# A change to a kernel

A Trainium2 kernel in raw Bass. Each change is traced through the code before it is run; then its result is given, and at the end why.

## The inputs

From the reference program:

~~~python
D_MODEL = 1024
BATCH = 1
SEQ = 256
DEPTH = 1
MEM_LEN = 256
MOBA_HEADS = 8
MOBA_HEAD_DIM = 64
MOBA_BLOCK = 256
MOBA_TOPK = 3
MOBA_Q_CHUNK = 32
RET_HEADS = 4
RET_QK_DIM = 128
RET_V_DIM = 128
RET_CHUNK = 128
ROPE_BASE = 10000.0
MEM_HEADS = 4
MEM_HEAD_DIM = 128
REL_BUCKETS = 32
REL_MAX_DIST = 2048
D_FF = 2816
CONV_WIDTH = 3
EPS = 1e-6
NEG_INF = -1e30
MOBA_W = MOBA_HEADS * MOBA_HEAD_DIM
RET_QK_W = RET_HEADS * RET_QK_DIM
RET_V_W = RET_HEADS * RET_V_DIM
MEM_W = MEM_HEADS * MEM_HEAD_DIM
IN_SIZES = (MOBA_W, MOBA_W, MOBA_W, RET_QK_W, RET_QK_W, RET_V_W, RET_V_W, MEM_W, D_MODEL, D_MODEL, D_MODEL)
IN_SPLIT_AT = tuple(int(s) for s in np.cumsum(IN_SIZES)[:-1])
D_IN = int(sum(IN_SIZES))
DEPTH_2 = 2
CHUNK = 64
RMS_EPS = 1e-6
M_HEADS = 4
M_HEAD_DIM = D_MODEL // 4
M_WIDTH = M_HEADS * M_HEAD_DIM
CONV_K = 4
P_GROUPS = 4
P_WINDOWS = (2, 4, 8, 16)
P_GROUP_DIM = D_MODEL // 4
P_WIDTH = P_GROUPS * P_GROUP_DIM
A_OUT_IN = M_WIDTH + P_WIDTH
C_HEADS = 8
def setup_inputs(seed=0):
    out = dict(first_inputs(seed))
    for name, value in second_inputs(seed + 1).items():
        if name != "x":
            out[name + "_2"] = value
    return out
def setup_inputs(seed=0):
    import zlib
    import numpy as np
    out = dict(_drawn_inputs(seed))
    spreads = {}
    factors = {'g_mix': 2.688,
     'ret_gn_gain': 5.795,
     'g_mem': 8.0,
     'g_ffn': 2.864,
     'conv_b': 2.73,
     'a_conv_b_2': 4.038,
     'a_head_norm_g_2': 7.662,
     'a_skip_2': 8.0,
     'c_norm_g_2': 8.0,
     'c_q_norm_g_2': 8.0,
     'c_kv_norm_g_2': 8.0,
     'c_qn_g_2': 8.0,
     'c_kn_g_2': 8.0}
    for name, (base, spread) in spreads.items():
        noise = np.random.default_rng([zlib.crc32(name.encode()), seed]).standard_normal(out[name].shape)
        drawn = base * np.exp(spread * noise) if base else spread * noise
        out[name] = jnp.asarray(drawn.astype(out[name].dtype))
    for name, factor in factors.items():
        out[name] = (out[name] * factor).astype(out[name].dtype)
    return out
~~~

## The kernel

This version passes the check below. Parts that the changes do not touch are left out, as marked.

~~~python
from contextlib import ExitStack
import numpy as np
import concourse.bass as bass
from concourse import mybir
F32 = mybir.dt.float32
F32R = mybir.dt.float32r
I32 = mybir.dt.int32
ALU = mybir.AluOpType
ACT = mybir.ActivationFunctionType
AX = mybir.AxisListType.X
P = 128
D = 1024
S = 256
T = S // P
KB = D // P
PIECE = 2048
RING = 3
EPS = 1e-6
SEED = float(0x5f3759df - (1 << 30) - (1 << 22))
NEG = -1e30
FF = 2816
FB = FF // P
# ... lines 23 to 28 stand in the diff
    ("wout", 4, 2, "res"), ("up", 22, 22, "dve"), ("down", 11, 2, "res"),
    ("xp", 4, 2, "dve"), ("zp", 4, 4, "dve"), ("pool", 1, 4, "dve"), ("xm", 4, 4, "dve"),
    ("om", 4, 2, "act"), ("zm", 4, 4, "dve"), ("wv", 1, 2, "act"), ("wq", 1, 4, "act"),
    ("wk", 1, 4, "act"), ("aout", 8, 2, "res"),
    ("cu", 4, 2, "act"), ("ukv", 2, 4, "act"), ("uq", 3, 3, "act"), ("cz", 4, 2, "dve"),
# ... lines 34 to 37 left out
def plan():
# ... lines 39 to 41 left out
    for name, np_, nc_, owner in PHASES:
        first[name] = (at, len(chunks))
        for c in range(nc_):
# ... lines 45 to 49 left out
            elif name in ("down", "aout", "cout"):
                end, inside = at + np_ - 1, False
            elif name in CROSSED:
# ... lines 53 to 60 left out
def p0(name):
    return FIRST[name][0]
def c0(name):
    return FIRST[name][1]
# ... lines 65 to 103 left out
LATE_SPLIT = (p0("up"), p0("xp") - 1, p0("xp"), p0("xp") + 1, p0("cu") - 1, p0("cu"), p0("cu") + 1)
PARTED = p0("cu") + 3
JOBS = [head_at(n) for n in range(MOBA0, MEM0 + MEM_H)]
def job(kind, h):
    return JOBS.index((kind, h))
SMAX = [j for j in range(len(JOBS)) if JOBS[j][0] != "ret"]
TURNED = [j for j in range(len(JOBS)) if JOBS[j][0] != "moba" or JOBS[j][1] % 2 == 0]
def program(nc, ins, out):
    ctx = ExitStack()
    with ctx:
        def sb(name, shape, dt=F32):
            return ctx.enter_context(nc.sbuf_tensor(name, shape, dt))
        def sem(name):
            return ctx.enter_context(nc.semaphore(name))
        def overlay(size, *groups):
            made = []
            for group in groups:
                with ExitStack() as own:
                    made.append([own.enter_context(nc.sbuf_tensor(*g)) for g in group])
            sb(f"overlay_{groups[0][0][0]}", [P, size // 4], F32)
            return made
# ... lines 125 to 140 stand in the diff
         [cz, qn_c, qp_c, kn_c, v_c, kpe, cu, cqhi, cqlo], [_7, _8, _9, _10, _11, _12, ohi, olo]] = overlay(
            57344,
            [("tok", [P, 14, T, 512], F32)],
            [("hthi", [P, FB, S], F32R), ("htlo", [P, FB, S], F32R),
             ("gbuf", [P, 2, 2, S], F32), ("ubuf", [P, 2, 2, S], F32), ("gfin", [P, D], F32)],
            [("ybhi", [P, KB, S], F32R), ("yblo", [P, KB, S], F32R), ("om", [P, T, D], F32),
             ("xmhi", [P, KB, S], F32R), ("xmlo", [P, KB, S], F32R), ("zm", [P, KB, S], F32),
             ("xc", [P, KB, S], F32)],
            [("f1", [P, PIECE], F32), ("f2", [P, PIECE], F32), ("f3", [P, PIECE], F32),
             ("q_ml", [P, KB, S], F32), ("k_ml", [P, KB, S], F32)],
            [("f4", [P, PIECE], F32), ("f5", [P, PIECE], F32), ("f6", [P, PIECE], F32),
             ("wsum_p", [P, 2, 2, PAD + S], F32), ("f20", [P, PIECE - 4 * (PAD + S)], F32), ("zp", [P, KB, S], F32),
             ("xpc", [P, KB, PAD + S], F32), ("wsum", [P, 2, 2, PAD + S], F32)],
# ... lines 154 to 160 left out
        [[xn], [qk_t, prob]] = overlay(
# ... lines 162 to 164 left out
        [[bias, decay, rcos, rsin, onehot, brows], [dm, icnt, _21, mtri, mmla, invf, _13, rows, csin, ccos, ang, kpr]] = overlay(
# ... lines 166 to 168 left out
            [("dm", [P, ML_H, TRI], F32), ("icnt", [P, 4, POOL_W], F32), ("under_mtri", [P, 448], F32),
             ("mtri", [P, S], F32), ("mmla", [P, TRI], F32),
             ("invf", [P, 32], F32), ("under_rows", [P, ML_H, P], F32),
# ... lines 172 to 183 left out
        rrow = sb("rrow", [P, S])
# ... lines 185 to 191 left out
        wgate = sb("wgate", [P, KB, 8])
        wghi = sb("wghi", [P, KB, 8], F32R)
        wglo = sb("wglo", [P, KB, 8], F32R)
# ... lines 195 to 198 left out
        qss = sb("qss", [P, T, MLA_H])
        kpss = sb("kpss", [P, T])
        rqk = sb("rqk", [P, 2, T, MLA_H])
        pe_k2 = pe_t[:, :, :].rearrange("p a (b m) -> p a b m", b=2)
        def pe_k(h):
# ... lines 204 to 210 stand in the diff
        s_lo = sem("lo_ready")
        s_mm = sem("piece_multiplied")
        s_part = sem("chunk_in_piece_multiplied")
        s_emptied = {"act": sem("chunk_emptied_by_act"), "dve": sem("chunk_emptied_by_dve"),
                     "res": sem("residual_added")}
        s_res = s_emptied["res"]
# ... lines 217 to 258 left out
        s_ot, s_ohi, s_olo, s_cz, s_co, s_out = (sem(n) for n in (
            "mla_o_turned", "mla_o_hi", "mla_o_lo", "mla_z_multiplied", "mla_out_multiplied", "out_ready"))
        s_lpt, s_kz = sem("mla_pe_turned"), sem("mla_pe_zeroed")
        s_lt, s_ltq, s_ltp, s_ls, s_lse, s_lx, s_lp, s_lpe, s_lo_, s_ln = (sem(n) for n in (
            "mla_turned", "mla_qk_copied", "mla_pe_copied", "mla_scored", "mla_biased", "mla_probs",
# ... lines 264 to 269 stand in the diff
        s_md = sem("max_rows_moved")
        s_mskip = sem("ml_skip_scaled")
        s_memset = sem("memset")
        s_store = sem("out_stored")
        rows_out = nc.dram_tensor("bias_row", (MOBA_H, TRI), F32, kind="Internal").ap()
        m_rows = nc.dram_tensor("max_rows", (ML_H, S), F32, kind="Internal").ap()
# ... lines 276 to 280 left out
        def wait_chunk(eng, c):
            _, _, piece, part = CHUNKS[c]
            if part is None:
                eng.wait_ge(s_mm, piece + 1)
            else:
                eng.wait_ge(s_part, part)
        def chunk_free(eng, c):
            if c >= 0:
                eng.wait_ge(s_emptied[CHUNKS[c][0]], CHUNKS[c][1])
        FOUR = [c0(name) + n for name in ("pool", "wq", "wk") for n in (2, 3)]
        def bank(c, t=0):
            return G[2 * (c % 2) + (1 if c in FOUR else t)]
# ... lines 293 to 295 left out
        DEST = {"yr": (x1hi, x1lo, 4), "ym": (x0hi, x0lo, 4), "merged": (x0hi, x0lo, 0),
                "ffn": (x1hi, x1lo, 0), "ml": (x0hi, x0lo, 0), "mla": (x0hi, x0lo, 0),
# ... lines 298 to 328 left out
        def out_bank(t, h):
            return G[2 * ((c0("cz") + t) % 2) + h]
# ... lines 331 to 335 left out
        def rs_col(name, t):
            n = 2 * SUMS.index(name) + t
            return rstd[:, n:n + 1]
        block = ctx.enter_context(nc.Block())
        @block.sync
        def _(sp):
            def memory(n):
                sp.dma_start(memt[:, 2 * n:2 * n + 2, :].rearrange("p k s -> p (k s)"),
                             ins["memt"][:, n * 2 * S:n * 2 * S + 2 * S]).then_inc(s_memt[n], 16)
# ... lines 345 to 365 left out
            sp.dma_start(xt[:, 0:4, :].rearrange("p k s -> p (k s)"), ins["xt"][:, 0:4 * S]).then_inc(s_xt[0], 16)
            next_piece(4)
            sp.dma_start(xt[:, 4:8, :].rearrange("p k s -> p (k s)"), ins["xt"][:, 4 * S:8 * S]).then_inc(s_xt[1], 16)
# ... lines 369 to 386 left out
        def _(pe):
            mm = nc.tensor.matmul
            def passes(o, xh, xl, wh, wl, start, stop):
                mm(o, xh, wh, start=start, stop=False)
                mm(o, xh, wl, start=False, stop=False)
                return mm(o, xl, wh, start=False, stop=stop)
            def passes_t(o, xh, xl, wh, wl, start, stop):
                mm(o, wh, xh, start=start, stop=False)
                mm(o, wh, xl, start=False, stop=False)
                return mm(o, wl, xh, start=False, stop=stop)
            def piece_ready(p):
                pe.wait_ge(s_lo, p + 1)
            def tokens_piece(p, xh, xl, kbs, banks, width, first, last, mid=None):
                r = p % RING
                for t in range(T):
                    ts = slice(t * P, t * P + P)
                    for j, kb in enumerate(kbs):
                        ws = slice(j * width, (j + 1) * width)
                        i = passes(banks[t][:, 0:width], xh[:, kb, ts], xl[:, kb, ts],
                                   whi[:, r, ws], wlo[:, r, ws],
                                   first and j == 0, last and j == len(kbs) - 1)
                    if t == 0 and mid:
                        mid()
                return i
            def channels_block(r, xh, xl, kbs, off, stride, o):
                for j, kb in enumerate(kbs):
# ... lines 413 to 418 stand in the diff
                for i in which:
                    for t in ts:
                        if name in ("ffn", "mla"):
                            wait_residual(pe, TURNED_FROM[name], i // 2, t)
                        if name == "ml":
# ... lines 424 to 429 left out
                    if name == "merged":
                        chunk_free(pe, c0("br") + 4 + i // 2)
                    if name == "ckv":
                        chunk_free(pe, c0("cu"))
                    if name == "cq":
                        chunk_free(pe, c0("cu") + 1)
                    if base + i >= 1:
                        pe.wait_ge(s_tlo, base + i if name in ("yr", "ym") else base)
                    if name == "mla":
                        pe.wait_ge(s_mya, ML_H)
# ... lines 440 to 448 left out
            def row_tile(n):
                pe.wait_ge(s_diag, n)
                for t in range(T):
                    i = mm(A[0][:, t * P:t * P + P], ones[:, :], junk[:, t * P:t * P + P], start=True, stop=True)
                i.then_inc(s_rm, 1)
            def crossed_channels(p, name, i_):
                c = c0(name) + i_ % 2
                if i_ < 2:
                    chunk_free(pe, c - 2)
                r = p % RING
                for b in range(4):
                    for j in range(4):
                        kb = 4 * (i_ // 2) + j
                        ws = slice(j * 512 + b * P, j * 512 + b * P + P)
                        i = passes_t(bank(c, b // 2)[:, b % 2 * S:b % 2 * S + S], x0hi[:, kb, :], x0lo[:, kb, :],
                                     whi[:, r, ws], wlo[:, r, ws], kb == 0 and b % 2 == 0, kb == KB - 1 and b % 2 == 1)
                return i
            def crossed_piece(p, name, i_, width, mid=None):
                c = c0(name) + i_ % 2
                if i_ < 2:
                    chunk_free(pe, c - 2)
                r = p % RING
                for t in range(T):
                    ts = slice(t * P, t * P + P)
                    for j in range(4):
                        kb = 4 * (i_ // 2) + j
                        ws = slice(j * width, j * width + width)
                        i = passes(bank(c, t)[:, 0:width], x0hi[:, kb, ts], x0lo[:, kb, ts],
                                   whi[:, r, ws], wlo[:, r, ws], kb == 0, kb == KB - 1)
# ... lines 478 to 482 left out
            def k_major(p, name, i_, h, t, src, first, last):
                ts = slice(t * P, t * P + P)
                for j, (xh, xl, kb) in enumerate(src):
                    ws = slice(j * D + h * 512, j * D + h * 512 + 512)
                    i = passes(bank(c0(name) + h, t)[:, :], xh[:, kb, ts], xl[:, kb, ts],
                               whi[:, p % RING, ws], wlo[:, p % RING, ws], first and j == 0, last and j == 1)
# ... lines 489 to 498 left out
            def last_two(p, name, i_):
# ... lines 500 to 508 left out
                i.then_inc(s_mm, 1)
                turn("ml" if name == "down" else "mla", (0, 1))
                for t in range(T):
                    i = k_major(p + 1, name, i_ + 1, 1, t, b, False, True)
                    i.then_inc(*((s_kt, 1) if t == 0 else (s_mm, 1)))
            def first_two_up(p):
# ... lines 515 to 527 left out
                for n in range(2):
# ... lines 529 to 532 left out
                    i.then_inc(s_mm, 1)
            def half_block(p, n, b, kb):
                r = (p + n) % RING
                ws = slice(b * P + kb * 2 * P, b * P + kb * 2 * P + P)
# ... lines 537 to 627 left out
            def head_weigh(p):
# ... lines 629 to 645 left out
                else:
                    pe.wait_ge(s_jpe, SMAX.index(j) + 1)
# ... lines 648 to 655 left out
            def rel_rows():
# ... lines 657 to 659 left out
                mm(A[3][0:MOBA_H, 0:TRI], relb[0:33, :], onehot[0:33, :], start=True, stop=True).then_inc(s_rb, 1)
# ... lines 661 to 666 left out
            def gate_shift():
                pe.wait_ge(s_gg, 1)
                mm(A[1][0:4, S:2 * S], ident[0:8, 4:8], rows[0:8, 0, :], start=True, stop=True).then_inc(s_gt, 1)
# ... lines 670 to 694 left out
            def ml_step(p):
# ... lines 696 to 698 left out
                pe.wait_ge(s_mp, min(e, ML_H))
# ... lines 700 to 783 left out
            def z_unit(e, mid=None):
# ... lines 785 to 792 left out
                for j in range(4):
# ... lines 794 to 796 left out
                    ws = slice(j * 512, j * 512 + 512)
                    i = passes(bank(c, t)[:, :], x0hi[:, kb, ts], x0lo[:, kb, ts], whi[:, p % RING, ws],
                               wlo[:, p % RING, ws], kb == 0, kb == KB - 1)
                if t == 1:
                    i.then_inc(s_mm, 1)
            def out_unit(e, mid=None):
# ... lines 803 to 810 left out
                for h in range(2):
                    if h and mid:
                        mid()
                    for j in range(2):
                        kb = 2 * i_ + j
                        ws = slice(j * D + h * 512, j * D + h * 512 + 512)
# ... lines 817 to 820 left out
                if t == 1 and i_ < 3:
                    i.then_inc(s_mm, 1)
# ... lines 823 to 847 left out
            def first_pieces():
                for p in range(4):
                    o = [bank(p // 2, t) for t in range(T)]
                    for half in range(2):
# ... lines 852 to 856 left out
                        for t, kb, ws in order_:
                            mm(o[t][:, :], x1hi[:, kb, t * P:t * P + P], whi[:, p % RING, ws], start=kb == 0, stop=False)
                        pe.wait_ge(s_lo if half else s_lo0, p + 1)
                        for t, kb, ws in order_:
                            mm(o[t][:, :], x1hi[:, kb, t * P:t * P + P], wlo[:, p % RING, ws], start=False, stop=False)
                        pe.wait_ge(s_inlo, pair + 1)
                        for t, kb, ws in order_:
                            i = mm(o[t][:, :], x1lo[:, kb, t * P:t * P + P], whi[:, p % RING, ws], start=False,
                                   stop=kb == KB - 1)
                    i.then_inc(s_mm, 1)
            keep_awake()
            first_pieces()
            for p in range(4, Z0):
# ... lines 870 to 895 left out
                if p in (p0("up") + 1, p0("down") + 10, p0("aout") + 7):
                    continue
# ... lines 898 to 905 left out
                elif name in CROSSED:
# ... lines 907 to 909 left out
                elif (name, i_) == ("up", 0):
                    first_two_up(p)
                    continue
                elif (name, i_) in (("down", 9), ("aout", 6)):
                    last_two(p, name, i_)
                    continue
                elif name in ("memkv", "qkv", "z", "om"):
                    xh, xl = (x1hi, x1lo) if name == "memkv" else (x0hi, x0lo)
                    c = c0(name) + i_ // 2
                    if i_ % 2 == 0:
                        chunk_free(pe, c - 2)
                    i = tokens_piece(p, xh, xl, range(4 * (i_ % 2), 4 * (i_ % 2) + 4),
                                     (bank(c, 0), bank(c, 1)), 512, i_ % 2 == 0, i_ % 2 == 1)
                elif name == "br":
# ... lines 924 to 926 left out
                            pe.wait_ge(s_yalo, 4)
                        else:
                            pe.wait_ge(s_tlo, sum(fills(("yr", "ym")[i_ // 2 - 1])[:2]))
                    chunk_free(pe, c - 2)
                    xh, xl = (x0hi, x0lo) if i_ >= 4 else (x1hi, x1lo)
# ... lines 932 to 937 stand in the diff
                    chunk_free(pe, c - (4 if name == "xm" and i_ < 2 else 2))
                    for b in range(2):
                        i = channels_block(r, xh, xl, range(KB), b * P, 2 * P,
                                           bank(c)[:, b * S:b * S + S])
                elif name in ("down", "aout"):
                    c = c0(name)
                    src = k_source(name, i_)
                    for h in range(2):
                        if i_ == 0:
                            chunk_free(pe, c - 2 + h)
                        for t in range(T):
                            i = k_major(p, name, i_, h, t, src, i_ == 0, False)
                elif name in ("pool", "wq", "wk"):
                    for g in range(4):
                        c = c0(name) + g
                        chunk_free(pe, c - (2 if g < 2 and name != "wk" else 4))
                        if name == "pool":
                            pe.wait_ge(s_mixlo, g + 1)
                            xh, xl = x1hi, x1lo
                        else:
                            pe.wait_ge(s_xclo, 4)
                            xh, xl = x1hi, x1lo
                        for d in range(2):
                            i = channels_block(r, xh, xl, (2 * g, 2 * g + 1), g * 512 + d * P, S,
                                               bank(c)[:, d * S:d * S + S])
# ... lines 963 to 968 left out
                elif name == "wv":
                    pe.wait_ge(s_xmlo, 4)
                    for pair in range(2):
                        c = c0(name) + pair
                        chunk_free(pe, c - 2)
                        for t in range(T):
                            for h in (2 * pair, 2 * pair + 1):
                                for j in range(2):
                                    ws = slice(h * 512 + j * S, h * 512 + j * S + S)
                                    o = bank(c, t)[:, (h % 2) * S:(h % 2) * S + S]
                                    ts = slice(t * P, t * P + P)
                                    i = passes(o, xmhi[:, 2 * h + j, ts], xmlo[:, 2 * h + j, ts],
                                               whi[:, r, ws], wlo[:, r, ws], j == 0, j == 1)
                        if pair == 0:
                            i.then_inc(s_part, 1)
                elif name == "uq":
                    c = c0(name) + i_
                    chunk_free(pe, c - 2)
                    for t in range(T):
                        ts = slice(t * P, t * P + P)
                        for j in range(3):
                            ws = slice(j * 512, j * 512 + 512)
                            i = passes(bank(c, t)[:, :], cqhi[:, 2 + j, ts], cqlo[:, 2 + j, ts],
                                       whi[:, r, ws], wlo[:, r, ws], j == 0, j == 2)
                elif name == "ukv":
                    for n in range(2):
                        c = c0(name) + 2 * i_ + n
                        chunk_free(pe, c - 2)
                        for t in range(T):
                            ts = slice(t * P, t * P + P)
                            for j in range(2):
                                ws = slice(j * D + n * 512, j * D + n * 512 + 512)
                                i = passes(bank(c, t)[:, :], cqhi[:, j, ts], cqlo[:, j, ts],
                                           whi[:, r, ws], wlo[:, r, ws], j == 0, j == 1)
                        if n == 0:
                            i.then_inc(s_part, 1)
                i.then_inc(s_mm, 1)
            mla_tail()
        @block.scalar
        def _(act):
# ... lines 1009 to 1013 left out
            def split(p):
# ... lines 1015 to 1017 left out
                if p >= RING:
                    act.wait_ge(s_mm, p - RING + 1)
                nc.scalar.copy(whi[:, p % RING, :], raw[:, p % RING, :]).then_inc(s_hi, 1)
# ... lines 1021 to 1040 left out
            def square(name, h, t):
# ... lines 1042 to 1047 left out
                dst = xn[:, t, c] if name in ("ffn", "mla") else sq[:, int(name == "ml"), t, h, :]
# ... lines 1049 to 1051 left out
            def row_copy(n):
                act.wait_ge(s_rm, n)
                nc.scalar.copy(rrow[:, :], A[0][:, 0:S]).then_inc(s_rrow, 1)
# ... lines 1055 to 1113 left out
            def split_half(p, h):
                r = p % RING
                act.wait_ge(s_piece[r] if h or p >= 2 else s_half_piece[p], 16 * (p // RING + 1))
                if p >= RING:
                    act.wait_ge(s_mm, p - RING + 1)
                nc.scalar.copy(whi[:, r, h * D:h * D + D], raw[:, r, h * D:h * D + D])\
                    .then_inc(s_hi if h else s_hi0, 1)
            def turn_hi(name, which):
                base, _, kbs = fills(name)
                hi, _, d0 = DEST[name]
                act.wait_ge(s_mm, FREE[name])
                for i in which:
                    if i == 2 and name in FREE_2:
                        act.wait_ge(s_mm, FREE_2[name])
# ... lines 1128 to 1138 left out
            def rel_copy():
                act.wait_ge(s_rb, 1)
                nc.scalar.copy(brows[0:MOBA_H, :], A[3][0:MOBA_H, 0:TRI]).then_inc(s_rbs, 1)
# ... lines 1142 to 1146 left out
            def head_act(p):
                if head_at(p - 2) and head_at(p - 2)[0] != "ret":
# ... lines 1149 to 1152 left out
                    nc.scalar.copy(prob_t[:, n % 2, 0:w], A[2][:, 0:w]).then_inc(s_jpe, 1)
                if head_at(p - 3) and head_at(p - 3)[0] == "moba" and head_at(p - 3)[1] % 2:
                    h = head_at(p - 3)[1]
                    act.wait_ge(s_yo, h // 2 + 1)
                    act.wait_ge(s_mm, p0("qkv"))
                    nc.scalar.copy(x1hi[:, h // 2, :], A[3][:, 0:S]).then_inc(s_yahi, 1)
# ... lines 1159 to 1176 left out
            def ml_act(p):
# ... lines 1178 to 1188 left out
                for h in {3: (0,), 4: (1,), 5: (2, 3)}.get(e, ()):
                    act.wait_ge(s_mya, h + 1)
                    act.wait_ge(s_mm, p0("aout"))
# ... lines 1192 to 1200 left out
            def xc_act(p):
# ... lines 1202 to 1210 left out
                if 0 <= i < 4:
                    act.wait_ge(s_silu, i + 1)
                    if i == 0:
                        act.wait_ge(s_mm, p0("xm"))
# ... lines 1215 to 1258 left out
            def z_tanh(n):
                act.wait_ge(s_csqr, 4)
                act.wait_ge(s_mm, Z0 + 2 * n + 2)
# ... lines 1262 to 1265 left out
            def mla_o_hi(h):
                act.wait_ge(s_ot, h + 1)
                if h == 0:
                    act.wait_ge(s_mm, Z0)
                nc.scalar.activation(ohi[:, h, :], A[0][:, 0:S], ACT.Copy, scale=0.5).then_inc(s_ohi, 1)
            def mla_pe_copies(k):
                act.wait_ge(s_lpt, k + 1)
                src = A[2 if k == 1 else 3]
                nc.scalar.copy(pe_q[:, k, 0:S], src[:, 0:S])
                nc.scalar.copy(pe_k(2 * k)[0:64, :], src[0:64, S:2 * S])
                nc.scalar.copy(pe_k(2 * k + 1)[64:128, :], src[64:128, S:2 * S]).then_inc(s_ltp, 1)
            def mla_tail():
# ... lines 1278 to 1281 left out
                for e in range(14):
# ... lines 1283 to 1286 left out
                    if 2 <= e < MLA_H + 2:
                        act.wait_ge(s_lp, e - 1)
                        nc.scalar.copy(prob_t[:, e % 2, 0:TRI], A[2][:, 0:TRI]).then_inc(s_lpe, 1)
# ... lines 1290 to 1304 left out
            def empty(p, late):
                for c, (owner, number, end, part) in enumerate(CHUNKS):
                    if end != p:
                        continue
                    name = [n for n, *_ in PHASES if c0(n) <= c][-1]
                    if late != (name in ("up", "xm", "zp", "zm")):
                        continue
# ... lines 1312 to 1316 left out
                    if name in ("up", "xm", "zp", "zm"):
                        chunk_free(act, c)
                    if name in ("memkv", "qkv", "z"):
                        slot = {"memkv": (8, 9), "qkv": range(8), "z": (10, 11, 12, 13, 1, 2)}[name][n]
                        if (name, n) == ("qkv", GR):
                            for t in range(T):
                                i = nc.scalar.activation(tok[:, 11, t, :], bank(c, t)[:, :], ACT.Tanh,
                                                         scale=hrstd[:, HALF["mix"], t:t + 1])
                            i.then_inc(s_tanh, 1)
                            continue
                        if n == 0 and name != "z":
                            act.wait_ge(s_rs, RS[{"memkv": "mem", "qkv": "mix"}[name]])
                        if name == "z" and n == 1:
                            chunk_free(act, c0("qkv") + GR)
# ... lines 1331 to 1334 left out
                        for t in range(T):
                            if name == "z":
                                done = nc.scalar.activation(tok[:, slot, t, :], bank(c, t)[:, :], ACT.Tanh,
                                                            scale=hrstd[:, HALF["mix"], t:t + 1])
                            else:
                                done = nc.scalar.activation(tok[:, slot, t, :], bank(c, t)[:, :], ACT.Copy,
                                                            scale=rs_col("mem" if name == "memkv" else "mix", t))
                    elif name == "up":
                        kind, i = n % 2, n // 2
# ... lines 1344 to 1349 stand in the diff
                                                     bias=pcol("conv_b", blk), scale=pcol("conv_w", 88 + blk))
                        o.then_inc(s_cv, 1)
                    elif name == "xm":
                        for b in range(2):
                            blk = 2 * n + b
                            nc.scalar.activation(xc[:, blk, :], prob[:, n % 2, b * S:b * S + S], ACT.Identity,
                                                 bias=pcol("a_conv_b", blk), scale=pcol("a_conv_w", 24 + blk))
                        nc.scalar.copy(xmhi[:, 2 * n:2 * n + 2, :].rearrange("p k s -> p (k s)"),
                                       prob[:, n % 2, :]).then_inc(s_cv, 1)
                    elif name in ("zp", "zm"):
                        dst, z = prob_t, (zp if name == "zp" else zm)
                        if n >= 2:
                            act.wait_ge(s_zd, (0 if name == "zp" else 4) + n - 1)
                        nc.scalar.activation(dst[:, n % 2, :],
                                             z[:, 2 * n:2 * n + 2, :].rearrange("p k s -> p (k s)"),
                                             ACT.Tanh, scale=0.5).then_inc(s_tanh, 1)
                    elif name == "om":
# ... lines 1367 to 1369 left out
                        for t in range(T):
                            done = nc.scalar.activation(om[:, t, n * 512:n * 512 + 512], bank(c, t)[:, :],
                                                        ACT.Tanh, scale=hrstd[:, HALF["ml"], t:t + 1])
                    elif name == "wv":
                        for t in range(T):
                            done = nc.scalar.copy(v_ml[:, t, 2 * n:2 * n + 2, 0:S],
                                                  bank(c, t)[:, :].rearrange("p (h d) -> p h d", d=S))
                    elif name in ("wq", "wk"):
                        dst = (q_ml if name == "wq" else k_ml)[:, 2 * n:2 * n + 2, :]
                        if name == "wq" and n == 0:
                            act.wait_ge(s_mm, p0("wv") + 1)
                        done = nc.scalar.activation(dst.rearrange("p k s -> p (k s)"), bank(c)[:, :],
                                                    ACT.Copy, scale=1.0 if name == "wq" else 1.0 / 16)
                    elif name == "cu":
# ... lines 1384 to 1386 left out
                        for t in range(T):
                            done = nc.scalar.activation(cu[:, t, a:a + CUW[n]], bank(c, t)[:, 0:CUW[n]],
                                                        ACT.Copy, scale=rs_col("mla", t))
                    elif name == "uq":
                        if n == 0:
                            act.wait_ge(s_rs, RS["cq"])
                        dst = (qp_c[:, :, :, :], qn_c[:, :, 0:4, :], qn_c[:, :, 4:8, :])[n]
                        for t in range(T):
                            done = nc.scalar.activation(dst[:, t].rearrange("p h d -> p (h d)"), bank(c, t)[:, :],
                                                        ACT.Copy, scale=rs_col("cq", t))
                    elif name == "ukv":
                        if n == 0:
                            act.wait_ge(s_rs, RS["ckv"])
                        dst = (kn_c, kn_c, v_c, v_c)[n][:, :, 4 * (n % 2):4 * (n % 2) + 4, :]
                        for t in range(T):
                            done = nc.scalar.activation(dst[:, t].rearrange("p h d -> p (h d)"), bank(c, t)[:, :],
                                                        ACT.Copy, scale=rs_col("ckv", t))
                    if owner == "act":
                        done.then_inc(s_emptied["act"], 1)
# ... lines 1406 to 1412 left out
            split_half(1, 0)
            input_hi("mem", (3,))
            split_half(1, 1)
            act.dma_start(relb[0:32, :], ins["rel_bias"]).then_inc(s_rel, 16)
            act.dma_start(onehot[:, :], ins["onehot"]).then_inc(s_onehot, 16)
# ... lines 1418 to 1423 stand in the diff
                elif p not in LATE_SPLIT and p > 0:
                    split(p + 2)
                empty(p - 1, True)
                if p == 2:
                    act.dma_start(xres[:, :, :].rearrange("p t d -> p (t d)"), ins["x"]).then_inc(s_x, 16)
# ... lines 1429 to 1442 left out
                if p == 20:
                    act.wait_ge(s_gat, 16)
                    nc.scalar.copy(wghi[:, :, :], wgate[:, :, :]).then_inc(s_gh, 1)
# ... lines 1446 to 1453 left out
                if p == p0("up"):
                    act.dma_start(gfin[:, :], ins["gfin"]).then_inc(s_gfin, 16)
                    for dst, src in ((icnt[:, :, :].rearrange("p g s -> p (g s)"), "icnt"),
                                     (mtri[:, :], "mtri"), (mmla[:, :], "mmla"), (invf[:, :], "invf")):
                        act.dma_start(dst, ins[src]).then_inc(s_c2, 16)
                gates_act(p)
                i = p - p0("up")
                if 3 < i < 25 and i % 2 == 0:
                    act.wait_ge(s_h, (i - 2) // 2)
                    k = i - 4
                    nc.scalar.copy(hthi[:, k:k + 2, :], ubuf[:, (k // 2) % 2, :, :]).then_inc(s_hhi, 1)
# ... lines 1465 to 1470 left out
                if p0("zp") <= p < p0("pool"):
                    b = p - p0("zp")
                    act.wait_ge(s_mixm, b + 1)
                    nc.scalar.copy(x1hi[:, 2 * b:2 * b + 2, :], xpc[:, 2 * b:2 * b + 2, PAD:PAD + S]).then_inc(s_mixhi, 1)
                if p == p0("pool") + 1:
                    for g in range(4):
                        chunk_free(act, c0("pool") + g)
                        nc.scalar.copy(ybhi[:, 2 * g:2 * g + 2, :].rearrange("p k s -> p (k s)"),
# ... lines 1479 to 1488 left out
        def _(dve):
# ... lines 1490 to 1500 left out
            def split(p):
# ... lines 1502 to 1504 left out
                V.tensor_tensor(wlo[:, p % RING, :], raw[:, p % RING, :],
                                whi[:, p % RING, :].bitcast(F32), ALU.subtract).then_inc(s_lo, 1)
# ... lines 1507 to 1534 left out
            def summed(name):
                dve.wait_ge(s_ss, SUMS.index(name) + 1)
# ... lines 1537 to 1561 left out
            def residual(name, h, t):
# ... lines 1563 to 1568 left out
                V.tensor_tensor(x, bank(c, t)[:, :], x, ALU.add).then_inc(s_res, 1)
# ... lines 1570 to 1639 left out
            def tanh_gate(name, n):
                dve.wait_ge(s_tanh, (1 if name == "zp" else 5) + n + 1)
                dst, th = (zp if name == "zp" else zm), prob_t
# ... lines 1643 to 1665 left out
            def pool_dve(p):
# ... lines 1667 to 1670 left out
                if p0("zp") <= p < p0("pool"):
                    b = p - p0("zp")
                    dve.wait_ge(s_mixhi, b + 1)
                    V.tensor_tensor(x1lo[:, 2 * b:2 * b + 2, :], xpc[:, 2 * b:2 * b + 2, PAD:PAD + S],
                                    x1hi[:, 2 * b:2 * b + 2, :].bitcast(F32), ALU.subtract).then_inc(s_mixlo, 1)
# ... lines 1676 to 1797 left out
            def gates_dve(p):
                q = p - p0("xp")
                if q == 4:
                    dve.wait_ge(s_gm, 1)
                    dve.wait_ge(s_rrow, 2)
                    V.tensor_tensor(rows[0:8, 0, :], A[1][0:8, 0:S], rrow[0:8, :], ALU.mult).then_inc(s_gg, 1)
# ... lines 1804 to 1903 left out
            def mla_pe_k():
                sq = junk[:, 0:P].rearrange("p (t d) -> p t d", t=T)
# ... lines 1906 to 1978 left out
            def z_gate(n):
# ... lines 1980 to 1983 left out
                i.then_inc(s_emptied["dve"], 1)
            def mla_tail():
# ... lines 1986 to 1988 left out
                for e in range(14):
                    if e in (3, 7):
                        dve.wait_ge(s_emptied["dve"], CHUNKS[c0("cz") + (e - 3) // 4][1])
# ... lines 1992 to 2021 left out
            def empty(p):
                for c, (owner, number, end, part) in enumerate(CHUNKS):
                    if end != p or owner != "dve":
                        continue
# ... lines 2026 to 2028 left out
                    if name == "qkv":
                        dve.wait_ge(s_tanh, 1)
                        for t in range(T):
                            i = V.scalar_tensor_tensor(tok[:, 6, t, :], tok[:, 11, t, :], 1.0, bank(c, t)[:, :],
                                                       ALU.add, ALU.mult)
                    elif name == "br":
                        br, half_ = divmod(n, 2)
                        zs = ((10, 11), (12, 13), (1, 2))[br][half_]
                        chunk_free(dve, c0("z") + 2 * br + half_)
                        for t in range(T):
                            i = V.scalar_tensor_tensor(tok[:, zs, t, :], tok[:, zs, t, :], 1.0, bank(c, t)[:, :],
# ... lines 2040 to 2044 left out
                    elif name == "xp":
# ... lines 2046 to 2049 left out
                        for t in range(T):
                            k = 4 * n + 2 * t
                            i = V.tensor_tensor(xpc[:, k:k + 2, PAD:PAD + S],
                                                bank(c, t)[:, :].rearrange("p (b s) -> p b s", b=2),
                                                rrow[:, :].unsqueeze(1).broadcast_to([P, 2, S]), ALU.mult)
                    elif name in ("up", "xm", "zp", "zm"):
                        if n == 0 and name == "up":
                            dve.wait_ge(s_rrow, 1)
                        if n >= 2 and name in ("up", "xm"):
                            dve.wait_ge(s_tap if name == "up" else s_tapx, n - 1)
                        dst = {"up": lambda: u_up[:, n % 2, :, :],
# ... lines 2061 to 2066 stand in the diff
                        dve.wait_ge(s_zd, n + 1)
                        for b in range(2):
                            blk = 2 * n + b
                            i = V.scalar_tensor_tensor(ybt[:, n, b * S:b * S + S], bank(c)[:, b * S:b * S + S],
                                                       hc(4 + blk), zp[:, blk, :], ALU.mult, ALU.mult)
                    i.then_inc(s_emptied["dve"], 1)
# ... lines 2073 to 2082 left out
            for p in range(Z0):
# ... lines 2084 to 2089 left out
                if p >= ML0 + ML_H:
# ... lines 2091 to 2095 left out
                elif p == 1:
                    split_half(3, 0)
                    split_half(3, 1)
                elif p not in LATE_SPLIT and p > 0 and p != p0("pool"):
                    split(p + 2)
                head_divide(p)
                if p < ML0 + ML_H:
# ... lines 2103 to 2146 left out
        def _(pool):
# ... lines 2148 to 2160 left out
            pool.dma_start(scratch.rearrange("h (p n) -> h p n", p=P),
                           rows_out.unsqueeze(1).broadcast_to([MOBA_H, P, TRI])).then_inc(s_rbd, 16)
# ... lines 2163 to 2213 left out
            pool.dma_start(m_rows, rows[0:ML_H, 2, :]).then_inc(s_md, 16)
            pool.wait_ge(s_md, 16)
            pool.dma_start(dm[:, :, 0:S], m_rows.unsqueeze(0).broadcast_to([P, ML_H, S])).then_inc(s_md, 16)
# ... lines 2217 to 2222 left out
            Q.tensor_tensor(dm[:, :, S:TRI], dm[:, :, S:TRI],
                            mtri[:, 0:P].unsqueeze(1).broadcast_to([P, ML_H, P]), ALU.add).then_inc(s_mw, 1)
            pool.wait_ge(s_mm, p0("zm") + 4)
            Q.memset(v_ml[:, :, :, S:S + 1], 1.0).then_inc(s_vones, 1)
# ... lines 2227 to 2244 left out
            for k in range(2):
# ... lines 2246 to 2251 left out
                Q.tensor_tensor(qpe[:, :, hs_, 32:64], tmp[:, 2], tmp[:, 3], ALU.add).then_inc(s_cpe, 1)
# ... lines 2253 to 2376 left out
~~~

## The check

Each version is built for the chip and then run in the instruction-level simulator with its race detector on. The run must end, and the outputs must be finite and agree with the reference within bounds. A version can fail by a data race, a semaphore race, a deadlock, NaN or inf, wrong values, a read of memory that it has not written, or a refusal by the build. The simulator fills memory that was never written with NaN and refuses most reads of bytes that still belong to an earlier tile.

## Change 1, to the kernel above

~~~diff
--- before.py
+++ after.py
@@ -23,6 +23,7 @@
 MOBA_H, RET_H, MEM_H, ML_H, MLA_H = 8, 4, 4, 4, 8
 TRI = 384
 POOL_W = 16
+SIDES = list(range(2, 22))
 PAD = POOL_W // 2
 PHASES = [
     ("memkv", 4, 2, "act"), ("qkv", 16, 8, "mix"), ("z", 12, 6, "act"), ("br", 6, 6, "dve"),
@@ -125,16 +126,17 @@
         raw = sb("raw", [P, RING, PIECE])
         whi = sb("whi", [P, RING, PIECE], F32R)
         wlo = sb("wlo", [P, RING, PIECE], F32R)
-        [[x0hi, x0lo], [_x0, xt], [u_up], [v_ml]] = overlay(
+        [[x0hi, x0lo], [_x0, xt], [u_up, u_lo], [v_ml]] = overlay(
             16384, [("x0hi", [P, KB, S], F32R), ("x0lo", [P, KB, S], F32R)],
             [("under_xt", [P, PIECE], F32), ("xt", [P, KB, S], F32)],
-            [("u_up", [P, 2, 2, S], F32)], [("v_ml", [P, T, ML_H, S + 1], F32)])
-        [[x1hi, x1lo], [_x2, pe_t, qpe], [pe_q], [_x1, memt], [sq]] = overlay(
-            16384, [("x1hi", [P, KB, S], F32R), ("x1lo", [P, KB, S], F32R)],
+            [("u_up", [P, 2, 2, S], F32), ("u_lo", [P, 2, S], F32)], [("v_ml", [P, T, ML_H, S + 1], F32)])
+        [[x1], [_x2, pe_t, qpe], [pe_q], [_x1, memt], [sq]] = overlay(
+            16384, [("x1", [P, 2, KB, S], F32R)],
             [("under_pe_t", [P, PIECE], F32), ("pe_t", [P, 2, 4 * P], F32), ("qpe", [P, T, MLA_H, 64], F32)],
             [("pe_q", [P, 4, 4 * P], F32)],
             [("under_memt", [P, PIECE], F32), ("memt", [P, KB, S], F32)],
             [("sq", [P, 2, T, 2, 512], F32)])
+        x1hi, x1lo = x1[:, 0, :, :], x1[:, 1, :, :]
         [[tok], [hthi, htlo, gbuf, ubuf, gfin],
          [ybhi, yblo, om, xmhi, xmlo, zm, xc], [_1, _2, _3, q_ml, k_ml],
          [_4, _5, _6, wsum_p, _20, zp, xpc, wsum],
@@ -204,7 +206,8 @@
             return pe_q[:, h, S:2 * S] if h < 4 else pe_k2[:, h // 2 - 2, h % 2, :]
         hm = [qk_t[:, i, :].rearrange("p (t d) -> p t d", t=T) for i in range(2)]
         ybt = om[:, :, :].rearrange("p t (n s) -> p (t n) s", s=512)
-        G = [ctx.enter_context(nc.psum_tensor(f"gemm{i}", [P, 512], F32)) for i in range(4)]
+        PAIRS = [ctx.enter_context(nc.psum_tensor(f"gemm{i}", [P, 2, 512], F32)) for i in range(2)]
+        G = [PAIRS[i // 2][:, i % 2, :] for i in range(4)]
         A = [ctx.enter_context(nc.psum_tensor(f"head{i}", [P, 512], F32)) for i in range(4)]
         s_piece = [sem(f"piece_loaded{i}") for i in range(RING)]
         s_hi = sem("hi_ready")
@@ -264,6 +267,7 @@
             "mla_probs_turned", "mla_probs_copied", "mla_weighed", "mla_done"))
         s_gat = sem("gate_weights_loaded")
         s_rc = sem("rotary_loaded")
+        s_side, s_scaled = sem("up_side_copied"), sem("up_scaled")
         s_zero, s_wsum = sem("zeros_ready"), sem("window_sums_ready")
         s_hm = sem("ml_h_gated")
         s_vones = sem("value_ones_ready")
@@ -413,6 +417,12 @@
                     ws = slice(off + j * stride, off + j * stride + P)
                     i = passes_t(o, xh[:, kb, :], xl[:, kb, :], whi[:, r, ws], wlo[:, r, ws],
                                  j == 0, j == len(kbs) - 1)
+                return i
+            def both_sides(o, r, b):
+                for kb in range(KB):
+                    ws = slice(b * P + kb * 2 * P, b * P + kb * 2 * P + P)
+                    mm(o.rearrange("p (a s) -> p a s", a=2), whi[:, r, ws], x1[:, :, kb, :], start=kb == 0, stop=False)
+                    i = mm(o[:, 0:S], wlo[:, r, ws], x1[:, 0, kb, :], start=False, stop=kb == KB - 1)
                 return i
             def turn(name, which, ts=(0, 1)):
                 base, n, kbs = fills(name)
@@ -932,6 +942,11 @@
                     kb0 = 0 if i_ // 2 == 0 else 4
                     i = tokens_piece(p, xh, xl, range(kb0, kb0 + 4), (bank(c, 0), bank(c, 1)), 512,
                                      True, True, (lambda: turn("merged", (0, 1))) if i_ == 5 else None)
+                elif name == "up" and i_ in SIDES:
+                    c = c0(name) + i_
+                    chunk_free(pe, c - 2)
+                    for b in range(2):
+                        i = both_sides(bank(c, b), r, b)
                 elif name in ("up", "zp", "xm", "zm"):
                     xh, xl = (x1hi, x1lo) if name == "up" else (x0hi, x0lo)
                     c = c0(name) + i_
@@ -1344,6 +1359,8 @@
                         buf = (gbuf, ubuf)[kind][:, i % 2, :, :]
                         if i >= 2:
                             act.wait_ge(s_hlo, i - 1)
+                        if n in SIDES:
+                            act.wait_ge(s_scaled, SIDES.index(n) + 1)
                         for b in range(2):
                             blk = kind * FB + 2 * i + b
                             o = nc.scalar.activation(buf[:, b, :], u_up[:, n % 2, b, :], ACT.Identity,
@@ -1418,6 +1435,9 @@
             split_half(2, 0)
             split_half(2, 1)
             for p in range(Z0):
+                if p - 1 - p0("up") in SIDES:
+                    act.wait_ge(s_mm, p)
+                    nc.scalar.copy(u_lo[:, :, :], PAIRS[(c0("up") + p - 1 - p0("up")) % 2][:, :, S:2 * S])                        .then_inc(s_side, 1)
                 if p == 1:
                     split_half(3, 0)
                     split_half(3, 1)
@@ -2061,6 +2081,14 @@
                                "xm": lambda: prob[:, n % 2, :].rearrange("p (b s) -> p b s", b=2),
                                "zp": lambda: zp[:, 2 * n:2 * n + 2, :],
                                "zm": lambda: zm[:, 2 * n:2 * n + 2, :]}[name]()
+                        if name == "up" and n in SIDES:
+                            dve.wait_ge(s_side, SIDES.index(n) + 1)
+                            V.tensor_tensor(dst, PAIRS[c % 2][:, :, 0:S], u_lo[:, :, :],
+                                            ALU.add).then_inc(s_emptied["dve"], 1)
+                            chunk_free(dve, c)
+                            V.tensor_tensor(dst, dst, rrow[:, :].unsqueeze(1).broadcast_to([P, 2, S]),
+                                            ALU.mult).then_inc(s_scaled, 1)
+                            continue
                         i = V.tensor_tensor(dst, bank(c)[:, :].rearrange("p (b s) -> p b s", b=2),
                                             rrow[:, :].unsqueeze(1).broadcast_to([P, 2, S]), ALU.mult)
                     elif name == "pool":
~~~

### Trace

1. Hunks in order.
 - `SIDES` = 2..21.
 - `u_lo` [P,2,S] goes behind `u_up` in the x0 overlay. `x1hi`/`x1lo` become views of one `x1` [P,2,KB,S].
 - `G[0..3]` become halves of two PSUM tensors `PAIRS[0..1]` [P,2,512].
 - Semaphores `s_side` and `s_scaled` are added.
 - `both_sides` is a new matmul helper, and an "up" branch of PE uses it for i_ in 2..21, filling both banks of a pair.
 - ACT waits `s_scaled` before the conv activation, and copies columns S:2S of the pair to `u_lo` at the top of iteration p.
 - DVE adds the halves, increments `s_emptied["dve"]`, then scales in place and increments `s_scaled`.

2. Space. `x1` is 2·8·256·4 = 16384 bytes, the overlay's size. `u_up` is 4096 bytes and `u_lo` 2048, together 6144 of 16384. PSUM: two tensors of 4 KiB plus four `A` tensors of 2 KiB make 16 KiB, the eight banks. Each `G[i]` is 512 fp32, one 2 KiB half, so a matmul stays in one bank if the pairs start on a bank edge, as they do when laid from the start. `x1hi[:, kb, ts]` and `.bitcast(F32)` act on a view with the same strides as before.

3. Is `both_sides` the same arithmetic? For block b, `mm(o as [P,2,256], whi, x1[:, :, kb, :])` puts whi·xhi in columns 0:256 and whi·xlo in 256:512. The moving operand is 512 columns, the limit. `mm(o[:, 0:S], wlo, x1[:, 0, kb, :])` adds wlo·xhi to columns 0:256. The sum of the halves is the three products of `passes_t`. The weight slice `b*P + kb*2*P` equals `off + j*stride` with off = b·P, stride = 2P. Same values.

4. Written bits. At kb = 0, `start=True` clears the bank's bits, then the instruction writes and sets all 512 columns. The wlo matmul then has `start=False` and accumulates on set bits. Later kb accumulate in both halves. Columns 256:512 never see `stop`; is that a fault? The Trainium skill's PSUM page says `last_mm` has no observable effect on hardware, so the data stands there. Each b has its own bank, so the second `start` clears nothing of the first.

5. Which banks? c0: memkv 0, qkv 2, z 10, br 16, wout 22, up 24, down 46. Chunk i_ = 2 is c = 26, pair 0, banks G[0] and G[1]; i_ = 3 is pair 1; i_ = 21 is c = 45, pair 1. ACT's index `(c0("up") + n) % 2` and DVE's `c % 2` agree with `bank`. No "up" chunk is in `FOUR`.

6. G[1] and G[3] were not used by the printed old path for "up". Are they free at i_ = 2? Their last visible user is wout (chunks 22, 23), emptied by DVE's `residual`. PE waits `wait_residual` in `turn("ffn")`, and `chunk_free(pe, c - 2)` waits for up chunk 0, emptied on DVE later in its queue. The body of `first_two_up` is left out, but DVE empties its chunks from `bank(c)` before that count is reached.

7. Reuse of a pair. For n = 2, PE's last matmul increments `s_mm`; ACT waits `s_mm >= p` with p = p0+3, i.e. piece p0+2 complete, and copies columns S:2S. DVE waits `s_side >= 1`, so its read of columns 0:S of the same banks starts after ACT's read has completed: no bank collision between them. The DVE add increments `s_emptied` on completion; PE at i_ = 4 waits on it. ACT's read is therefore covered transitively. Meanwhile i_ = 3 goes into pair 1. For n = 20 and 21, `down` waits `chunk_free(pe, c - 2 + h)`, chunks 44 and 45, for pairs 0 and 1.

8. Is `u_lo` overwritten too early? The copy for n+1 comes in iteration p+1. In iteration p, `empty(p - 1, True)` made ACT wait `s_scaled >= SIDES.index(n) + 1`. DVE's scale starts only after `chunk_free(dve, c)`, so after the add that read `u_lo`. The order holds for n = 2, 12 and 20 alike.

9. `u_lo` covers bytes 4096..6143, that is x0hi kb 4 and 5. Before: x0 is the merged operand of wout; the first copy waits `s_mm >= p0("up") + 3`, past wout's last matmul, and PE needed x0lo finished for those. After: x0 is refilled by the "ml" turn around down's end, issued after the `s_scaled` wait for n = 21 on ACT; the low half is DVE's own. `v_ml`'s ones wait `s_mm >= p0("zm") + 4`. All later.

10. In-place scaling. `s_emptied` now rises before `u_up` is scaled. Who reads `u_up` on that count? ACT's conv does `chunk_free(act, c)`, but now also waits `s_scaled`, values 1..20 for n = 2..21. The tap code is left out. It adds into the buffer that ACT's activation writes and signals by `s_cv`, which follows `s_scaled`; a reader waiting on `s_cv` is ordered. The DVE read-after-write on `dst` has its own semaphore wait between add and multiply. `continue` skips the final increment, so the count is still one per chunk.

11. DVE's write to `u_up[n % 2]` keeps `wait_ge(s_tap, n - 1)` ahead of `dst`. The `rrow` wait was taken at n = 0 on the same queue.

12. Deadlock? ACT's new `s_mm >= p` wait equals the one that `split(p + 2)` makes in that iteration (p + 2 − 3 + 1 = p), so it adds no new dependency on PE. DVE's wait on `s_side` needs ACT at the top of iteration p. DVE's `split(p + 2)` already needs ACT's split in iteration p, a later point, so for work placed after the split no cycle is added. ACT's `s_scaled` wait needs only DVE's next instruction, which waits on its own add. The placement of DVE's `empty` call is left out; an earlier place would still need only ACT's start of p.

13. Operand rules. The add has one PSUM input and one SBUF input, the multiply has SBUF inputs only, and outputs are fp32. ACT's copy reads a [P,2,256] pattern over two banks; the Trainium skill's errata page says a single instruction may read multiple PSUM banks. Shapes match throughout.

14. Weighing: no printed line leads to a fault. The riskiest new access is the scale in place behind an early `s_emptied`, closed for ACT by `act.wait_ge(s_scaled, SIDES.index(n) + 1)`; what remains open is the unseen tap reader and whether the builder accepts two-bank tensors. The forecast is a pass.

Verdict before the run: it passes the check (chance of passing: 82 in 100).

### Result

The version passed the check.

## Why change 1 passed

A near version read memory that it had not written, or went out of bounds:

~~~text
RuntimeError: Attempt to read data for sbuf tensor x1 (id: 19) accessed memory that's potentially conflicting with
  - x1hi (line 123, 
~~~

From that version to this one:

~~~diff
--- before.py
+++ after.py
@@ -131,10 +131,11 @@
             [("under_xt", [P, PIECE], F32), ("xt", [P, KB, S], F32)],
             [("u_up", [P, 2, 2, S], F32), ("u_lo", [P, 2, S], F32)], [("v_ml", [P, T, ML_H, S + 1], F32)])
-        [[x1hi, x1lo], [x1], [_x2, pe_t, qpe], [pe_q], [_x1, memt], [sq]] = overlay(
-            16384, [("x1hi", [P, KB, S], F32R), ("x1lo", [P, KB, S], F32R)], [("x1", [P, 2, KB, S], F32R)],
+        [[x1], [_x2, pe_t, qpe], [pe_q], [_x1, memt], [sq]] = overlay(
+            16384, [("x1", [P, 2, KB, S], F32R)],
             [("under_pe_t", [P, PIECE], F32), ("pe_t", [P, 2, 4 * P], F32), ("qpe", [P, T, MLA_H, 64], F32)],
             [("pe_q", [P, 4, 4 * P], F32)],
             [("under_memt", [P, PIECE], F32), ("memt", [P, KB, S], F32)],
             [("sq", [P, 2, T, 2, 512], F32)])
+        x1hi, x1lo = x1[:, 0, :, :], x1[:, 1, :, :]
         [[tok], [hthi, htlo, gbuf, ubuf, gfin],
          [ybhi, yblo, om, xmhi, xmlo, zm, xc], [_1, _2, _3, q_ml, k_ml],
~~~

The easiest place to break was the operand `x1[:, :, kb, :]` in `both_sides`, which reads the hi and lo halves as one 512-column moving operand. Those bytes are written under the names `x1hi` and `x1lo`, by ACT's and DVE's turn copies. What keeps it right is `x1hi, x1lo = x1[:, 0, :, :], x1[:, 1, :, :]`: the halves are views of the one tensor `x1`, so writer and reader share a tensor.

The near version made `x1hi` and `x1lo` tensors of one group of the overlay and `x1` a separate tensor of another group, over the same addresses. Its run refused: "Attempt to read data for sbuf tensor x1 ... accessed memory that's potentially conflicting with - x1hi". The bytes were there, but belonged to another tensor. The rule comes from the check's statement and this message: most reads through one tensor of bytes last written through another are refused, and this one was.

The other new hand-offs close in the printed code, except where they rest on left-out code, such as the tap reader of `u_up`. `PAIRS` serves as the parent of `G` in the same way. DVE's add waits for `s_side`, so it follows ACT's read of the same two banks; PE's refill waits on `s_emptied`, which rises after that add; ACT's conv waits on `s_scaled`.

The trace in hindsight. The forecast was right, but step 2 treats the views only as size and stride; no step asks under which name the bytes of `x1` are written, the point on which the near version failed. Steps 7, 8 and 10 carry the ordering correctly.

The values in step 10 hold, since `SIDES.index(n) + 1` gives 1 to 20 for n = 2..21, whichever kind of block n is.

Step 6 rests on the left-out `first_two_up` and `wait_residual`, step 10 on the left-out tap reader, step 12 on the unseen place of DVE's `empty`. The pass settles the two-bank tensors for the build and those orders for the simulator; the chip was not run.

To carry over. When a change reads two buffers through one wider operand, check that their writers use views of that same tensor: this simulator refuses most reads through an overlaid second tensor of bytes last written through another.
